# A change to a kernel

A Trainium2 kernel in Tile. Each change is traced through the code before it is run; then its result is given, and at the end why.

## The inputs

From the reference program:

~~~python
D_MODEL = 1024
BATCH = 1
SEQ = 1024
DEPTH = 2
DEC_BATCH = 1
DEC_SEQ = 512
PAST_LEN = 128
GRID_W = 64
POOL_WIDTH = 512
POOL_GROUPS = 4
POOL_GROUP_DIM = POOL_WIDTH // POOL_GROUPS
POOL_WINDOWS = (2, 4, 8, 16)
MLSTM_HEADS = 4
MLSTM_HEAD_DIM = 128
MLSTM_WIDTH = MLSTM_HEADS * MLSTM_HEAD_DIM
MLSTM_CHUNK = 128
CONV_WIDTH = 3
N_DIRS = 2
IN0_SIZES = (POOL_WIDTH, POOL_WIDTH, MLSTM_WIDTH, MLSTM_WIDTH, MLSTM_WIDTH, MLSTM_WIDTH, N_DIRS * MLSTM_HEADS, N_DIRS * MLSTM_HEADS)
IN0_WIDTH = sum(IN0_SIZES)
IN0_SPLIT_POINTS = tuple(int(s) for s in np.cumsum(IN0_SIZES)[:-1])
OUT0_WIDTH = POOL_WIDTH + MLSTM_WIDTH
ATTN_HEADS = 8
KV_HEADS = 2
HEAD_DIM = 128
ATTN_WIDTH = ATTN_HEADS * HEAD_DIM
KV_WIDTH = KV_HEADS * HEAD_DIM
Q_BLOCK = 128
ROPE_THETA = 10000.0
AXIS_DIM = HEAD_DIM // 2
IN1_SIZES = (ATTN_WIDTH, KV_WIDTH, KV_WIDTH, ATTN_WIDTH)
IN1_WIDTH = sum(IN1_SIZES)
IN1_SPLIT_POINTS = tuple(int(s) for s in np.cumsum(IN1_SIZES)[:-1])
LN_EPS = 1e-5
def setup_inputs(seed: int = 0) -> dict:
    key = jax.random.key(seed)
    ks = jax.random.split(key, 24)
    f32 = jnp.float32
    nrm = lambda k, shape: jax.random.normal(k, shape, f32)
    return {
        'x_prompt': nrm(ks[0], (BATCH, SEQ, D_MODEL)),
        'x_sample': nrm(ks[1], (DEC_BATCH, DEC_SEQ, D_MODEL)),
        'w_in_even': nrm(ks[2], (N_EVEN, D_MODEL, IN0_WIDTH)) * D_MODEL ** -0.5,
        'w_pool': nrm(ks[3], (N_EVEN, POOL_GROUPS, POOL_GROUP_DIM, POOL_GROUP_DIM)) * POOL_GROUP_DIM ** -0.5,
        'pool_scale': 1.0 + 0.1 * nrm(ks[4], (N_EVEN, POOL_WIDTH)),
        'conv_w': nrm(ks[5], (N_EVEN, CONV_WIDTH, MLSTM_WIDTH)) * CONV_WIDTH ** -0.5,
        'conv_b': 0.02 * nrm(ks[6], (N_EVEN, MLSTM_WIDTH)),
        'w_q_m': nrm(ks[7], (N_EVEN, MLSTM_HEADS, MLSTM_HEAD_DIM, MLSTM_HEAD_DIM)) * MLSTM_HEAD_DIM ** -0.5,
        'w_k_m': nrm(ks[8], (N_EVEN, MLSTM_HEADS, MLSTM_HEAD_DIM, MLSTM_HEAD_DIM)) * MLSTM_HEAD_DIM ** -0.5,
        'b_gate_i': 0.1 * nrm(ks[9], (N_EVEN, N_DIRS, MLSTM_HEADS)),
        'b_gate_f': 3.0 + 3.0 * jax.random.uniform(ks[10], (N_EVEN, N_DIRS, MLSTM_HEADS), f32),
        'mh_norm_g': 1.0 + 0.02 * nrm(ks[11], (N_EVEN, MLSTM_WIDTH)),
        'skip': 1.0 + 0.1 * nrm(ks[12], (N_EVEN, MLSTM_WIDTH)),
        'w_out_even': nrm(ks[13], (N_EVEN, OUT0_WIDTH, D_MODEL)) * (OUT0_WIDTH ** -0.5 * BETA),
        'w_in_odd': nrm(ks[14], (N_ODD, D_MODEL, IN1_WIDTH)) * D_MODEL ** -0.5,
        'q_norm_g': 1.0 + 0.02 * nrm(ks[15], (N_ODD, HEAD_DIM)),
        'k_norm_g': 1.0 + 0.02 * nrm(ks[16], (N_ODD, HEAD_DIM)),
        'w_out_odd': nrm(ks[17], (N_ODD, ATTN_WIDTH, D_MODEL)) * (ATTN_WIDTH ** -0.5 * BETA),
        'ln_g': 1.0 + 0.02 * nrm(ks[18], (DEPTH, D_MODEL)),
        'ln_b': 0.02 * nrm(ks[19], (DEPTH, D_MODEL)),
    }
def setup_inputs(seed=0):
    import zlib
    import numpy as np
    out = dict(_drawn_inputs(seed))
    spreads = {}
    factors = {'pool_scale': 4.528,
     'conv_b': 5.776,
     'b_gate_i': 8.0,
     'mh_norm_g': 8.0,
     'skip': 6.254,
     'w_in_odd': 3.381,
     'q_norm_g': 8.0,
     'k_norm_g': 8.0,
     'w_out_odd': 3.375}
    for name, (base, spread) in spreads.items():
        noise = np.random.default_rng([zlib.crc32(name.encode()), seed]).standard_normal(out[name].shape)
        drawn = base * np.exp(spread * noise) if base else spread * noise
        out[name] = __import__('jax').numpy.asarray(drawn.astype(out[name].dtype))
    for name, factor in factors.items():
        out[name] = (out[name] * factor).astype(out[name].dtype)
    return out
~~~

## The kernel

This version passes the check below. Parts that the changes do not touch are left out, as marked.

~~~python
from contextlib import ExitStack
import numpy as np
import concourse.bass as bass
import concourse.tile as tile
from concourse import mybir
from concourse._compat import with_exitstack
F32 = mybir.dt.float32
F32R = mybir.dt.float32r
AF = mybir.ActivationFunctionType
ALU = mybir.AluOpType
AX = mybir.AxisListType
PSUM = bass.MemoryType.PSUM
DRAM = bass.MemoryType.DRAM
P = 128
D = 1024
KD = D // P
H = 4
DH = 128
TP, TS = 1024, 512
ALPHA = float(4 ** 0.25)
LN_EPS = 1e-5
RMS_EPS = 1e-6
# ... lines 23 to 28 stand in the diff
        self.seqs = {"p": (TP, "xT_p", "x_p"), "s": (TS, "xT_s", "x_s")}
        d = ctx.enter_context(tc.tile_pool(name="dram", bufs=1, space=DRAM))
        self.act0, self.x1, self.act1 = {}, {}, {}
        self.vd, self.thd, self.rd, self.decd, self.qd, self.zd = {}, {}, {}, {}, {}, {}
        self.z0, self.xcd = {}, {}
        self.vb = 2
        for s, (T, _, _) in self.seqs.items():
# ... lines 36 to 42 left out
            self.xcd[s] = d.tile([H, P, T], F32, name=f"xcd_{s}")
# ... lines 44 to 54 left out
    def mm(self, out, lhsT, rhs, start, stop):
        self.nc.tensor.matmul(out, lhsT=lhsT, rhs=rhs, start=start, stop=stop)
    def wunit(self, src, name, n=512):
        raw = self.wp.tile([P, n], F32, tag="wraw", name=f"{name}_r", bufs=self.rbufs)
        self.load(raw, src)
        wh = self.wp.tile([P, n], F32R, tag="wh", name=f"{name}_h", bufs=self.wbufs)
        wl = self.wp.tile([P, n], F32R, tag="wl", name=f"{name}_l", bufs=self.wbufs)
        self.hi_pool(wh, raw)
        self.lo_dve(wl, raw, wh)
        return wh, wl
    def proj_f(self, src, xh, xl, groups, pool, tag, name):
# ... lines 66 to 71 stand in the diff
                for o, g in zip(out, groups):
                    self.mm(o, wh[:, c], xh[k][g], k == 0, False)
# ... lines 74 to 79 stand in the diff
        cp = self.cp = self.ctx.enter_context(self.tc.tile_pool(name="const", bufs=1))
        self.idn = cp.tile([P, P], F32, name="idn")
        self.load(self.idn, a["idn"])
        self.mhalf = cp.tile([P, 8], F32, name="mhalf")
        nc.vector.memset(self.mhalf, -0.5)
    def rstd(self, pool, var, eps, shape, name):
        ve = pool.tile([P, shape], F32, tag="ve", name=f"{name}_ve", bufs=2)
# ... lines 87 to 90 left out
    def consts0(self, ctx):
        nc, a = self.nc, self.a
        cp = ctx.enter_context(self.tc.tile_pool(name="const0", bufs=1))
# ... lines 94 to 99 left out
        wg = cp.tile([P, KD, 16], F32, name="wg")
        self.load(wg, a["w0g"])
        self.wg = cp.tile([P, KD, 32], F32R, name="wgs")
        self.hi_pool(self.wg[:, :, 0:16], wg)
        self.lo_dve(self.wg[:, :, 16:32], wg, self.wg[:, :, 0:16])
# ... lines 105 to 110 left out
                raw = self.wp.tile([P, 512], F32, tag="wraw", name=f"{n}_r", bufs=self.rbufs)
# ... lines 112 to 119 left out
    def vcol(self, kind, h):
        i = {"w0": 0, "w1": 1, "w2": 2, "cb": 3, "skip": 4, "g": 5, "ps": 6}[kind]
        return self.vec[:, 4 * i + h:4 * i + h + 1]
    def layer0(self, seqs):
        nc, tc, a = self.nc, self.tc, self.a
        groups = [(s, g) for s in seqs for g in range(self.seqs[s][0] // 512)]
        with ExitStack() as ctx:
            mp = ctx.enter_context(tc.tile_pool(name="mm0", bufs=4, space=PSUM))
            mq = ctx.enter_context(tc.tile_pool(name="ms0", bufs=4, space=PSUM))
            self.colp = ctx.enter_context(tc.tile_pool(name="col", bufs=1))
            xp = ctx.enter_context(tc.tile_pool(name="x0", bufs=1))
            x0 = {s: ([[None] * 2 for _ in range(KD)], [[None] * 2 for _ in range(KD)]) for s in seqs}
            self.cols, self.decs = {}, {}
            first = seqs[0]
            with ExitStack() as c1:
                st = c1.enter_context(tc.tile_pool(name="st0", bufs=3))
# ... lines 136 to 138 left out
                gp = c1.enter_context(tc.tile_pool(name="gate", bufs=1))
                for piece in range(2):
                    units = []
                    for gi, (s, g) in enumerate(groups):
                        xh, xl = x0[s]
                        pool, tag = ((mp, "mm"), (mq, "ms"))[gi % 2]
                        acc = [pool.tile([P, 512], F32, tag=tag, name=f"t{s}{piece}{g}{i}") for i in range(4)]
                        for k in range(KD):
                            if gi == 0:
                                units.append(self.wunit(a["w0t"][piece, k], f"wt{piece}{k}"))
                            if piece == 0:
                                self.load_x(s, k, g, xh, xl, xp if s == first else xq, st)
                            wh, wl = units[k]
                            for i in range(4):
                                c = slice(i * P, (i + 1) * P)
                                self.mm(acc[i], xh[k][g][:, c], wh, k == 0, False)
                                self.mm(acc[i], xh[k][g][:, c], wl, False, False)
                                self.mm(acc[i], xl[k][g][:, c], wh, False, k == KD - 1)
                        for i in range(4):
                            n = 4 * g + i
                            t = st.tile([P, 512], F32, tag="th", name=f"ev{s}{piece}{n}")
# ... lines 160 to 163 left out
                                nc.scalar.activation(t, acc[i], AF.Tanh, scale=0.5)
                                self.load(self.thd[s][n], t)
                        if piece == 0 and gi == 0:
                            self.consts0b()
                    if piece == 0:
                        for s in seqs:
                            self.gates(s, *x0[s], gp, mq)
# ... lines 171 to 191 stand in the diff
            raw = st.tile([P, 512], F32, tag="xr", name=f"xr{s}{k}{g}", bufs=3)
        else:
            raw = self.wp.tile([P, 512], F32, tag="wraw", name=f"xr2{s}{k}{g}", bufs=self.rbufs)
        self.load(raw, self.a["xT_" + s][k * P:(k + 1) * P, g * 512:(g + 1) * 512])
        xh[k][g] = xp.tile([P, 512], F32R, tag=f"xh{k}{g}", name=f"xh{s}{k}{g}")
        xl[k][g] = xp.tile([P, 512], F32R, tag=f"xl{k}{g}", name=f"xl{s}{k}{g}")
        self.hi_act(xh[k][g], raw)
        self.lo_dve(xl[k][g], raw, xh[k][g])
    def gates(self, s, xh, xl, gp, mq):
        nc = self.nc
# ... lines 202 to 212 stand in the diff
        nc.vector.tensor_tensor(out=gt, in0=t[:, :, 0:16], in1=t[:, :, 16:32], op=ALU.add)
        nc.vector.tensor_tensor(out=gt, in0=gt, in1=self.bg.unsqueeze(1).to_broadcast([P, NT, 16]), op=ALU.add)
        gi = gp.tile([P, NT, 36], F32, tag="gi", name=f"gi{s}")
        lf = gp.tile([P, NT, 36], F32, tag="lf", name=f"lf{s}")
        nc.gpsimd.memset(gi, 0.0)
        nc.gpsimd.memset(lf, 0.0)
        nc.vector.tensor_copy(gi[:, :, 0:4], gt[:, :, 0:4])
        nc.vector.tensor_copy(gi[:, :, 32:36], gt[:, :, 4:8])
        ax = gp.tile([P, NT, 8], F32, tag="ax", name=f"ax{s}")
# ... lines 222 to 226 left out
        mn = gp.tile([P, NT, 8], F32, tag="mn", name=f"mn{s}")
# ... lines 228 to 233 left out
        for src, dst in ((lf, LF), (gi, GI)):
            for g in range(NG):
                pt = mq.tile([P, 512], F32, tag="ms", name=f"gtr{s}")
# ... lines 237 to 243 left out
        mk = gp.tile([36, NT, P], F32, tag="mk", name=f"mk{s}")
# ... lines 245 to 248 left out
        f, b = slice(0, 4), slice(32, 36)
# ... lines 250 to 260 left out
        mprev = gp.tile([36, NT], F32, tag="mp", name=f"mp{s}")
        nc.gpsimd.memset(mprev, M_INIT)
        if NT > 1:
            nc.vector.tensor_copy(mprev[f, 1:NT].unsqueeze(2), mv[f, 0:NT - 1, P - 1:P])
            nc.vector.tensor_copy(mprev[b, 0:NT - 1].unsqueeze(2), mv[b, 1:NT, 0:1])
        gm = gp.tile([36, NT], F32, tag="gm", name=f"gm{s}")
# ... lines 267 to 269 left out
        dec = gp.tile([36, NT], F32, tag="dec", name=f"dec{s}")
        nc.vector.tensor_tensor(out=dec, in0=gm, in1=mprev, op=ALU.add)
        nc.scalar.activation(dec, dec, AF.Exp)
        for d, q in ((0, f), (1, b)):
            self.load(self.decd[s][4 * d:4 * d + 4, :], dec[q, :])
        rv = r.rearrange("p (n l) -> p n l", l=P)
        av = GI.rearrange("p (n l) -> p n l", l=P)
        nc.vector.tensor_tensor(out=rv, in0=rv, in1=mprev.unsqueeze(2).to_broadcast([36, NT, P]), op=ALU.add)
        nc.vector.tensor_tensor(out=ggv, in0=av, in1=gm.unsqueeze(2).to_broadcast([36, NT, P]), op=ALU.add)
        col = self.cols[s] = {}
        for n, src, fn, sc in (("a", GI, AF.Copy, 1.0), ("ws", gg, AF.Exp, 1.0), ("ex", LF, AF.Exp, 1.0), ("en", m, AF.Exp, -1.0)):
            pt = mq.tile([P, NT, 64], F32, tag="ms", name=f"ct{s}{n}")
            for i in range(NT):
                nc.tensor.transpose(pt[:, i, 0:36], src[:, i * P:(i + 1) * P], self.idn[0:36, 0:36])
            c = self.colp.tile([P, NT, 2, 4], F32, name=f"col{s}{n}")
            nc.scalar.activation(c, pt.rearrange("p n (d j) -> p n d j", j=32)[:, :, :, 0:4], fn, scale=sc)
            col[n] = c
        dec_ = self.decs[s] = self.colp.tile([P, 8, NT], F32, name=f"decb{s}")
        self.load(dec_.rearrange("p a n -> p (a n)"), self.decd[s].rearrange("a n -> (a n)").partition_broadcast(P))
    def xb_proj(self, s, h, xh, xl, hp, mp):
        nc = self.nc
        T = self.seqs[s][0]
        NG = T // 512
# ... lines 293 to 317 stand in the diff
        col, dec = self.cols[s], self.decs[s]
        vh = hp.tile([P, NTP, 130], F32R, tag="vh", name=f"vh{s}{h}", bufs=self.vb)
# ... lines 320 to 326 stand in the diff
            self.lo_dve(vl[:, n, :], v, vh[:, n, 0:P])
        xc = hp.tile([P, TP], F32, tag="xc", name=f"xc{s}{h}")
        xv = xc[:, 0:T]
        nc.vector.tensor_scalar(xv, xb[:, 0:T], self.vcol("w0", h), self.vcol("cb", h), ALU.mult, ALU.add)
        nc.vector.scalar_tensor_tensor(out=xv, in0=xb[:, 1:T + 1], scalar=self.vcol("w1", h), in1=xv, op0=ALU.mult, op1=ALU.add)
# ... lines 332 to 342 stand in the diff
            cl = hp.tile([P, 512], F32R, tag="xcl", name=f"xcl{s}{h}{g}")
            kh = hp.tile([P, 512], F32R, tag="kh", name=f"kh{s}{h}{g}")
            kl = hp.tile([P, 512], F32R, tag="kl", name=f"kl{s}{h}{g}")
            self.hi_pool(ch, xc[:, gc])
            self.lo_dve(cl, xc[:, gc], ch)
            for n, oh, ol in (("wq", qh[:, gc], ql[:, gc]), ("wk", kh, kl)):
                wh, wl = self.wsm[n]
                ps = mp.tile([P, 512], F32, tag="mm", name=f"{n}{s}{h}{g}")
                self.mm(ps, wh[:, hc], ch, True, False)
                self.mm(ps, wh[:, hc], cl, False, False)
# ... lines 353 to 358 stand in the diff
                c = slice(i * P, (i + 1) * P)
                self.mm(ps[:, c], ch[:, c], wh[:, hc], True, False)
# ... lines 361 to 366 stand in the diff
            for d in range(2):
                for i in range(4):
                    c = slice(i * P, (i + 1) * P)
                    nc.scalar.activation(w[:, d, c], w[:, d, c], AF.Exp, bias=col["a"][:, 4 * g + i, d, h:h + 1])
                wv = w[:, d, :].rearrange("p (c l) -> p c l", l=P)
# ... lines 372 to 377 stand in the diff
                t = slice(g * 512 + i * P, g * 512 + (i + 1) * P)
                self.mm(ps[:, c], kh[:, c], qh[:, t], True, False)
                self.mm(ps[:, c], kh[:, c], ql[:, t], False, False)
                self.mm(ps[:, c], kl[:, c], qh[:, t], False, True)
            ph = hp.tile([P, 2, 512], F32R, tag="ph", name=f"ph{s}{h}{g}")
            pl = hp.tile([P, 2, 512], F32R, tag="pl", name=f"pl{s}{h}{g}")
            for d in range(2):
# ... lines 385 to 390 stand in the diff
                pa = mq.tile([P, 2, 130], F32, tag="ms", name=f"A{s}{h}{n}")
                for d in range(2):
                    self.mm(pa[:, d, :], ph[:, d, c], vh[:, n, :], True, False)
# ... lines 394 to 399 stand in the diff
            cn = (j, NT - 1 - j)
            if j > 0:
                pb = mq.tile([P, 2, 130], F32, tag="ms", name=f"B{s}{h}{j}")
                for d in range(2):
                    t = slice(cn[d] * P, (cn[d] + 1) * P)
                    self.mm(pb[:, d, :], qh[:, t], ch[:, d, :], True, False)
                    self.mm(pb[:, d, :], qh[:, t], cl[:, d, :], False, False)
                    self.mm(pb[:, d, :], ql[:, t], ch[:, d, :], False, True)
                for d in range(2):
# ... lines 409 to 414 stand in the diff
                for d in range(2):
                    ws = col["ws"][:, cn[d], d, h:h + 1]
                    nc.scalar.activation(kwh[:, d, :], kt[:, cn[d], :], AF.Copy, scale=ws)
                    nc.vector.scalar_tensor_tensor(out=kwl[:, d, :], in0=kt[:, cn[d], :], scalar=ws, in1=kwh[:, d, :].bitcast(F32),
                                                   op0=ALU.mult, op1=ALU.subtract)
                pu = mq.tile([P, 2, 130], F32, tag="ms", name=f"U{s}{h}{j}")
                for d in range(2):
                    n = cn[d]
                    self.mm(pu[:, d, :], kwh[:, d, :], vh[:, n, :], True, False)
                    self.mm(pu[:, d, 0:128], kwh[:, d, :], vl[:, n, :], False, False)
                    self.mm(pu[:, d, :], kwl[:, d, :], vh[:, n, :], False, True)
                if j == 0:
                    nc.scalar.copy(C, pu)
                else:
                    for d in range(2):
                        nc.vector.scalar_tensor_tensor(out=C[:, d, :], in0=C[:, d, :], scalar=dec[:, 4 * d + h, cn[d]:cn[d] + 1],
                                                       in1=pu[:, d, :], op0=ALU.mult, op1=ALU.add)
                ch = hp.tile([P, 2, 130], F32R, tag="ch", name=f"ch{s}{h}{j}", bufs=2)
# ... lines 433 to 439 stand in the diff
        NT, NG = T // P, T // 512
        den = N[:, 0:NT, :, 128:129]
        ab = hp.tile([P, TP // P, 2], F32, tag="ab", name=f"ab{s}{h}")[:, 0:NT, :]
        abv = ab.unsqueeze(3)
        nc.vector.tensor_scalar(abv, den, -1.0, None, ALU.mult)
        nc.vector.tensor_tensor(out=abv, in0=abv, in1=den, op=ALU.max)
        nc.vector.tensor_tensor(out=abv, in0=abv, in1=self.cols[s]["en"][:, :, :, h:h + 1], op=ALU.max)
        nc.vector.reciprocal(out=ab, in_=ab)
        for g in range(NG):
            gc = slice(g * 512, (g + 1) * 512)
            sz = self.silu_z(s, 4 + h, g, hp)
            xc = hp.tile([P, 512], F32, tag="xcr", name=f"xcr{s}{h}{g}")
            self.load(xc, self.xcd[s][h, :, gc])
            th = hp.tile([P, 4, P], F32, tag="th", name=f"th{s}{h}{g}")
            self.load(th, self.thd[s][4 * g:4 * g + 4, :, h * P:(h + 1) * P].rearrange("n p f -> p n f"))
            hs = hp.tile([P, 4, P], F32, tag="hs", name=f"hs{s}{h}{g}")
            bs = hp.tile([P, 4, 6], F32, tag="bs", name=f"bs{s}{h}{g}")
            mv = hp.tile([P, 4, 2], F32, tag="mv", name=f"mv{s}{h}{g}")
            for i in range(4):
                n = 4 * g + i
# ... lines 460 to 479 stand in the diff
        NG = T // 512
        w = WINDOWS[gi]
        left = w // 2
        right = w - 1 - left
        xa = self.xa = hp.tile([P, TP + 15], F32, tag="xa", name=f"xa{s}{gi}")
# ... lines 485 to 491 stand in the diff
        nc = self.nc
        T = self.seqs[s][0]
        NG = T // 512
        w = WINDOWS[gi]
        left = w // 2
        right = w - 1 - left
        xa = self.xa
        wh, wl = self.wsm["wpool"]
        hc = slice(gi * P, (gi + 1) * P)
        for g in range(NG):
            gc = slice(g * 512, (g + 1) * 512)
            cur, ln, step = xa[:, g * 512:g * 512 + 512 + w - 1], 512 + w - 1, 1
            for i in range(gi + 1):
                nxt = hp.tile([P, 526], F32, tag=f"y{i % 2}", name=f"y{s}{gi}{g}{i}")
                ln -= step
                nc.gpsimd.tensor_tensor(out=nxt[:, 0:ln], in0=cur[:, 0:ln], in1=cur[:, step:step + ln], op=ALU.add)
                cur, step = nxt, step * 2
            if g == 0:
                nc.vector.tensor_tensor(out=cur[:, 0:left], in0=cur[:, 0:left], in1=self.edge[:, gi, 0:left], op=ALU.mult)
            if g == NG - 1 and right:
# ... lines 512 to 529 stand in the diff
        for k in range(KD):
            for half in range(2):
                c = slice(half * 512, (half + 1) * 512)
                raw = wop.tile([P, 512], F32, tag="raw", name=f"{wn}r{k}{half}", bufs=3)
                self.load(raw, self.a[wn][k, :, c])
                self.hi_pool(wh[k][:, c], raw)
                self.lo_dve(wl[k][:, c], raw, wh[k][:, c])
# ... lines 537 to 543 left out
    def out_tile(self, name, act, res, dst, wts, gb, op, mp, tag):
        nc = self.nc
        (wh, wl), (g, b) = wts, gb
        ar = op.tile([P, KD, P], F32, tag="ar", name=f"ar{name}", bufs=2)
        self.load(ar, act.rearrange("k p t -> p k t"))
        ah = op.tile([P, KD, P], F32R, tag="ah", name=f"ah{name}")
        al = op.tile([P, KD, P], F32R, tag="al", name=f"al{name}")
        self.hi_act(ah, ar)
        self.lo_dve(al, ar, ah)
        xr = op.tile([P, D], F32, tag="xr", name=f"xr{name}", bufs=2)
        self.load(xr, res)
        ps = [mp.tile([P, 512], F32, tag=tag, name=f"o{name}{i}") for i in range(2)]
        for k in range(KD):
            for i in range(2):
                c = slice(i * 512, (i + 1) * 512)
                self.mm(ps[i], ah[:, k, :], wh[k][:, c], k == 0, False)
                self.mm(ps[i], ah[:, k, :], wl[k][:, c], False, False)
            for i in range(2):
                c = slice(i * 512, (i + 1) * 512)
                self.mm(ps[i], al[:, k, :], wh[k][:, c], False, k == KD - 1)
        bs = op.tile([P, 2, 6], F32, tag="bs", name=f"bs{name}", bufs=2)
        for i in range(2):
            c = slice(i * 512, (i + 1) * 512)
# ... lines 567 to 576 left out
    def out_proj(self, layer, wn, seqs, act, res, dst):
        tc = self.tc
        with ExitStack() as ctx:
            wop = ctx.enter_context(tc.tile_pool(name=f"wo{layer}", bufs=1))
            op = ctx.enter_context(tc.tile_pool(name=f"op{layer}", bufs=1))
            mp = ctx.enter_context(tc.tile_pool(name=f"om{layer}", bufs=4, space=PSUM))
            wts = self.out_weights(wop, wn)
            gb = self.ln_consts(wop, layer)
            for s in seqs:
                for n in range(self.seqs[s][0] // P):
                    self.out_tile(f"{layer}{s}{n}", act[s][:, :, n * P:(n + 1) * P], res[s](n), dst[s](n), wts, gb, op, mp, "om")
    def rope_consts(self, tp, which):
# ... lines 589 to 592 left out
        for i, n in enumerate(("cos", "sin")):
# ... lines 594 to 598 left out
    def rope(self, ps, nh, n, tabs, tp, name):
# ... lines 600 to 610 left out
        ct, st = tabs
        nc.vector.tensor_tensor(out=t1[:, 0:W].rearrange("p (h f) -> p h f", f=P), in0=ps.rearrange("p (h f) -> p h f", f=P),
                                in1=ct[:, n:n + 1, :].to_broadcast([P, nh, P]), op=ALU.mult)
        for h in range(nh):
            c = slice(h * P, (h + 1) * P)
            v = lambda x: x.rearrange("p (a b f) -> p a b f", b=2, f=32)
            nc.vector.tensor_tensor(out=v(t2[:, c]), in0=v(ps[:, c])[:, :, ::-1, :], in1=v(st[:, n, :]), op=ALU.mult)
        nc.gpsimd.tensor_tensor(out=t1[:, 0:W], in0=t1[:, 0:W], in1=t2[:, 0:W], op=ALU.add)
        return t1, rs
    def layer1_proj(self, seqs):
        nc, tc, a = self.nc, self.tc, self.a
        groups = [(s, g) for s in seqs for g in range(self.seqs[s][0] // 512)]
        with ExitStack() as ctx:
            xp = ctx.enter_context(tc.tile_pool(name="x1p", bufs=1))
# ... lines 625 to 627 left out
            mp = ctx.enter_context(tc.tile_pool(name="mm1", bufs=6, space=PSUM))
            mq = ctx.enter_context(tc.tile_pool(name="tr1", bufs=2, space=PSUM))
            XH, XL = [], []
            for gi, (s, g) in enumerate(groups):
                hi = xp.tile([P, KD, 512], F32R, name=f"x1h{gi}")
                lo = xp.tile([P, KD, 512], F32R, name=f"x1l{gi}")
                XH.append(hi)
                XL.append(lo)
                for i in range(4):
                    for half in range(2):
                        xr = tp.tile([P, 512], F32, tag=f"t{1 + half}", name=f"x1r{gi}{i}{half}", bufs=2)
                        self.load(xr, self.x1[s][4 * g + i, :, half * 512:(half + 1) * 512])
                        pt = mq.tile([P, 512], F32, tag="tr", name=f"x1t{gi}{i}{half}")
                        for j in range(4):
                            nc.tensor.transpose(pt[:, j * P:(j + 1) * P], xr[:, j * P:(j + 1) * P], self.idn)
                        ks, c = slice(4 * half, 4 * half + 4), slice(i * P, (i + 1) * P)
# ... lines 644 to 648 left out
            for gi, (s, g) in enumerate(groups):
                acc = [mp.tile([P, 512], F32, tag="mm", name=f"kv{gi}{i}") for i in range(4)]
                for k in range(KD):
# ... lines 652 to 654 left out
                    for i in range(4):
                        c = slice(i * P, (i + 1) * P)
                        self.mm(acc[i], XH[gi][:, k, c], wh, k == 0, False)
                        self.mm(acc[i], XH[gi][:, k, c], wl, False, False)
                        self.mm(acc[i], XL[gi][:, k, c], wh, False, k == KD - 1)
                for i in range(4):
# ... lines 661 to 664 left out
                    pt = mq.tile([P, 512], F32, tag="tr", name=f"kT{gi}{i}")
                    for h in range(2):
                        c = slice(h * P, (h + 1) * P)
# ... lines 668 to 670 left out
                    tcs = slice(n * P, (n + 1) * P)
# ... lines 672 to 674 left out
            for piece in range(2):
                units = []
                for gi, (s, g) in enumerate(groups):
                    acc = [mp.tile([P, 512], F32, tag="mm", name=f"q{piece}{gi}{i}") for i in range(4)]
                    for k in range(KD):
# ... lines 680 to 682 left out
                        for i in range(4):
                            c = slice(i * P, (i + 1) * P)
                            self.mm(acc[i], XH[gi][:, k, c], wh, k == 0, False)
                            self.mm(acc[i], XH[gi][:, k, c], wl, False, False)
                            self.mm(acc[i], XL[gi][:, k, c], wh, False, k == KD - 1)
                    for i in range(4):
                        n = 4 * g + i
                        t1, rs = self.rope(acc[i], 4, n, tabs, tp, f"q{piece}{gi}{i}")
                        nc.vector.tensor_scalar(self.rq[s][:, n, 4 * piece:4 * piece + 4], rs, QK_SCALE, None, ALU.mult)
                        pt = mq.tile([P, 512], F32, tag="tr", name=f"qT{piece}{gi}{i}")
                        for h in range(4):
                            c = slice(h * P, (h + 1) * P)
                            nc.tensor.transpose(pt[:, c], t1[:, c], self.idn)
                        qs = tp.tile([P, 512], F32, tag="ev", name=f"qs{piece}{gi}{i}", bufs=2)
                        nc.scalar.copy(qs, pt)
# ... lines 698 to 706 stand in the diff
                    self.load(self.zd[s][b, :, g * 512:(g + 1) * 512], z)
    def attention_unit(self, s, kv, n, ap, sp, pp, mp):
        nc = self.nc
        T = self.seqs[s][0]
        nm = f"{s}{kv}{n}"
        hs, ts = slice(4 * kv, 4 * kv + 4), slice(n * P, (n + 1) * P)
        qr = ap.tile([P, 4, P], F32, tag="qr", name=f"qr{nm}", bufs=2)
        self.load(qr, self.qd[s][hs, :, ts].rearrange("h p t -> p h t"))
        sz = ap.tile([P, 4, P], F32, tag="sz", name=f"sz{nm}", bufs=2)
        self.load(sz, self.zd[s][hs, :, ts].rearrange("h p t -> p h t"))
        qh = ap.tile([P, 4, P], F32R, tag="qh", name=f"qh{nm}", bufs=2)
        ql = ap.tile([P, 4, P], F32R, tag="ql", name=f"ql{nm}", bufs=2)
        self.hi_pool(qh, qr)
        self.lo_dve(ql, qr, qh)
        prs = []
        for h in range(4):
            S = sp.tile([P, T], F32, tag="S", name=f"S{nm}{h}")
            for lh, rh, st, sp_ in ((qh, self.Kh, True, False), (qh, self.Kl, False, False), (ql, self.Kh, False, True)):
                for c in range(T // 512):
                    cs = slice(c * 512, (c + 1) * 512)
                    self.mm(S[:, cs], lh[:, h, :], rh[s][:, kv, cs], st, sp_)
# ... lines 728 to 737 left out
        o = mp.tile([P, 512], F32, tag="om", name=f"O{nm}")
        NC = T // P
        for c in range(NC):
# ... lines 741 to 747 left out
            vc = slice(kv * P, (kv + 1) * P)
# ... lines 749 to 751 left out
        nc.vector.tensor_tensor(out=sz.rearrange("p h t -> p (h t)"), in0=sz.rearrange("p h t -> p (h t)"), in1=o, op=ALU.mult)
        self.load(self.act1[s][hs, :, ts].rearrange("h p t -> p h t"), sz)
    def layer1(self, seqs, y):
        tc = self.tc
        with ExitStack() as ctx:
            kvp = ctx.enter_context(tc.tile_pool(name="kv", bufs=1))
            self.Kh, self.Kl, self.Vh, self.Vl, self.rq = {}, {}, {}, {}, {}
            for s in seqs:
                T = self.seqs[s][0]
# ... lines 761 to 765 left out
            self.layer1_proj(seqs)
# ... lines 767 to 771 left out
            mp = ctx.enter_context(tc.tile_pool(name="am", bufs=2, space=PSUM))
            wts = gb = None
            for s in reversed(seqs):
                for n in range(self.seqs[s][0] // P):
                    for kv in range(2):
                        self.attention_unit(s, kv, n, ap, sp, pp, mp)
# ... lines 778 to 780 left out
                    self.out_tile(f"1{s}{n}", self.act1[s][:, :, n * P:(n + 1) * P], self.x1[s][n], y[s][n * P:(n + 1) * P, :],
                                  wts, gb, op, mp, "om")
@with_exitstack
def body(ctx, tc, a, upto=99, seqs="ps"):
    K = Kern(ctx, tc, a)
    K.consts()
    with ExitStack() as c0:
        K.consts0(c0)
        K.layer0(seqs)
    if upto >= 1:
        xin = {s: (lambda n, s=s: a[f"x_{s}"][n * P:(n + 1) * P, :]) for s in "ps"}
        K.out_proj(0, "wo0", seqs, K.act0, xin, {s: (lambda n, s=s: K.x1[s][n]) for s in "ps"})
    if upto >= 3:
        K.layer1(seqs, {s: a["y_" + s] for s in seqs})
# ... lines 795 to 805 left out
def edge_table():
    e = np.ones((4, 16), np.float32)
    for i, w in enumerate(WINDOWS):
# ... lines 809 to 814 left out
def layout(inp):
# ... lines 816 to 827 left out
    o["w0f"] = blocks(np.concatenate([w[:, 0:1024], w[:, 1024:1536], w[:, 2560:3072]], 1))
# ... lines 829 to 840 left out
    o["w1z"] = blocks(w[:, 1536:2560])
# ... lines 842 to 850 left out
def kernel(**inputs):
    import concourse.bacc as bacc
    from concourse.bass_utils import run_bass_kernel_spmd
    arrays = layout(inputs)
    nc = bacc.Bacc("TRN2", target_bir_lowering=False, num_devices=1, dynamic_dma_scratch_size=1024)
    a = {n: nc.dram_tensor(n, v.shape, mybir.dt.from_np(v.dtype), kind="ExternalInput").ap() for n, v in arrays.items()}
    for n, shape in _OUTS.items():
        a[n] = nc.dram_tensor(n, shape, F32, kind="ExternalOutput").ap()
# ... lines 859 to 862 left out
~~~

## The check

Each version is built for the chip and then run in the instruction-level simulator with its race detector on. The run must end, and the outputs must be finite and agree with the reference within bounds. A version can fail by a data race, a semaphore race, a deadlock, NaN or inf, wrong values, a read of memory that it has not written, or a refusal by the build. The simulator fills memory that was never written with NaN and refuses most reads of bytes that still belong to an earlier tile. Tile gives a tile its slot at its first write; tiles of one tag take their slots in the order in which the code first writes them, while other ready work may be reordered; a deadlock over slots is found when the kernel is built. The race detector takes semaphore waits and drains, with what follows from them, as order. Queue order serves between TensorE's matmuls and transposes, except in the row-tile case below; on another engine it does not order a compute instruction's write after an earlier compute instruction's read, whatever the distance. It also counts as data races, when nothing orders them, two engines on one PSUM bank and 32-partition quadrant, reads included; two matmuls from different row tiles of one tiling mode into one bank and quadrant; and two Pool instructions in which different Q7 cores both read or both write the same 16 partitions, the cores being counted from each operand's start partition. A wait on an engine's compute instruction covers its earlier compute instructions. Most reads of SBUF or PSUM bytes last written under another tensor's name are refused, padding included.

## Change 1, to the kernel above

~~~diff
--- before.py
+++ after.py
@@ -23,6 +23,21 @@
 WINDOWS = (2, 4, 8, 16)
 M_INIT = -1e30
 QK_SCALE = float(DH ** -0.5)
+def drain(gen):
+    while True:
+        try:
+            next(gen)
+        except StopIteration as e:
+            return e.value
+def merge(*streams):
+    live = [[g, 0, n] for g, n in streams]
+    while live:
+        m = min(live, key=lambda e: (e[1] + 0.5) / e[2])
+        try:
+            next(m[0])
+            m[1] += 1
+        except StopIteration:
+            live.remove(m)
 class Kern:
     def __init__(self, ctx, tc, a):
         self.ctx, self.tc, self.nc, self.a = ctx, tc, tc.nc, a
@@ -66,6 +81,7 @@
         out = [pool.tile([P, 512], F32, tag=tag, name=f"{name}_{g}") for g in groups]
         for u in range(2):
             wh, wl = self.wunit(src[u], f"{name}u{u}")
+            yield
             for kk in range(4):
                 k = 4 * u + kk
                 c = slice(kk * P, (kk + 1) * P)
@@ -74,6 +90,7 @@
                     self.mm(o, wh[:, c], xl[k][g], False, False)
                 for o, g in zip(out, groups):
                     self.mm(o, wl[:, c], xh[k][g], False, k == KD - 1)
+                yield
         return out
     def consts(self):
         nc, a = self.nc, self.a
@@ -171,21 +188,51 @@
             self.wp = ctx.enter_context(tc.tile_pool(name="w1", bufs=1))
             self.wbufs, self.rbufs = 4, 2
             hp = ctx.enter_context(tc.tile_pool(name="hd", bufs=1))
-            for s in seqs:
-                xh, xl = x0[s]
-                if s != first:
-                    for k in range(KD):
-                        self.load_x(s, k, 0, xh, xl, xp, None)
-                xb = self.xb_proj(s, 0, xh, xl, hp, mp)
-                for h in range(H):
-                    st = self.head_mix(s, h, xb, hp, mp, mq)
-                    if h + 1 < H:
-                        xb = self.xb_proj(s, h + 1, xh, xl, hp, mp)
-                    self.z_proj(s, 4 + h, xh, xl, hp, mp)
-                    self.z_proj(s, h, xh, xl, hp, mp)
-                    self.pool_proj(s, h, xh, xl, hp, mp)
-                    self.head_fin(s, h, st, hp, mq)
-                    self.pool_group(s, h, hp, mp)
+            heads = [(s, h) for s in seqs for h in range(H)]
+            self.xbt, self.Nt, self.state = {}, {}, {}
+            ar = (hp, mp, mq)
+            def fill(items):
+                for kind, s, h in items:
+                    if kind == "x":
+                        for k in range(KD):
+                            self.load_x(s, k, 0, *x0[s], xp, None)
+                    elif kind == "xb":
+                        self.xbt[s, h] = yield from self.xb_proj(s, h, *x0[s], hp, mp)
+                    elif kind == "zb":
+                        yield from self.z_proj(s, 4 + h, *x0[s], hp, mp)
+                    elif kind == "za":
+                        yield from self.z_proj(s, h, *x0[s], hp, mp)
+                    else:
+                        yield from self.pool_proj(s, h, *x0[s], hp, mp)
+                        yield from self.pool_group(s, h, hp, mp)
+            def steps(items):
+                return sum(10 if kind != "xa" else 10 + 2 * self.seqs[s][0] // 512 for kind, s, h in items if kind != "x")
+            plan = self.fill_plan(seqs)
+            drain(fill([("xb", *heads[0])]))
+            merge((self.early(*heads[0], *ar), self.n_early(heads[0][0])), (fill(plan[0]), steps(plan[0])))
+            for i, (s, h) in enumerate(heads):
+                jobs = [(self.late(s, h, *ar), self.n_late(s)), (fill(plan[i + 1]), max(1, steps(plan[i + 1])))]
+                if i + 1 < len(heads):
+                    jobs.insert(1, (self.early(*heads[i + 1], *ar), self.n_early(heads[i + 1][0])))
+                merge(*jobs)
+    def fill_plan(self, seqs):
+        if len(seqs) == 1:
+            s = seqs[0]
+            return [[("zb", s, 0), ("xb", s, 1)],
+                    [("zb", s, 1), ("za", s, 0), ("xa", s, 0), ("xb", s, 2)],
+                    [("zb", s, 2), ("za", s, 1), ("xa", s, 1), ("xb", s, 3)],
+                    [("zb", s, 3), ("za", s, 2), ("xa", s, 2)],
+                    [("za", s, 3), ("xa", s, 3)]]
+        p, s = seqs
+        return [[("zb", p, 0), ("xb", p, 1)],
+                [("zb", p, 1), ("za", p, 0), ("xa", p, 0), ("xb", p, 2)],
+                [("zb", p, 2), ("za", p, 1), ("xa", p, 1), ("za", p, 2), ("xb", p, 3)],
+                [("zb", p, 3), ("xa", p, 2), ("za", p, 3), ("xa", p, 3), ("x", s, 0), ("xb", s, 0)],
+                [("zb", s, 0), ("za", s, 0), ("xa", s, 0), ("xb", s, 1)],
+                [("zb", s, 1), ("za", s, 1), ("xb", s, 2)],
+                [("zb", s, 2), ("xa", s, 1), ("xb", s, 3)],
+                [("zb", s, 3), ("za", s, 2), ("xa", s, 2)],
+                [("za", s, 3), ("xa", s, 3)]]
     def load_x(self, s, k, g, xh, xl, xp, st):
         T = self.seqs[s][0]
         if st is not None:
@@ -202,11 +249,13 @@
         T = self.seqs[s][0]
         NT, NG = T // P, T // 512
         pg = mq.tile([P, NT, 32], F32, tag="ms", name=f"pg{s}")
-        for n in range(NT):
-            g, c = n // 4, slice((n % 4) * P, (n % 4 + 1) * P)
-            for k in range(KD):
-                self.mm(pg[:, n, :], xh[k][g][:, c], self.wg[:, k, :], k == 0, False)
-                self.mm(pg[:, n, 0:16], xl[k][g][:, c], self.wg[:, k, 0:16], False, k == KD - 1)
+        for k in range(KD):
+            for n in range(NT):
+                g, c = n // 4, slice((n % 4) * P, (n % 4 + 1) * P)
+                self.mm(pg[:, n, :], xh[k][g][:, c], self.wg[:, k, :], k == 0 and n == 0, False)
+            for n in range(NT):
+                g, c = n // 4, slice((n % 4) * P, (n % 4 + 1) * P)
+                self.mm(pg[:, n, 0:16], xl[k][g][:, c], self.wg[:, k, 0:16], False, k == KD - 1 and n == NT - 1)
         t = gp.tile([P, NT, 32], F32, tag="gt", name=f"gt{s}")
         nc.scalar.copy(t, pg)
         gt = gp.tile([P, NT, 16], F32, tag="gs", name=f"gs{s}")
@@ -293,25 +342,28 @@
         t = hp.tile([P, TP + 2], F32, tag="xbp", name=f"xbp{s}{h}")
         nc.gpsimd.memset(t[:, 0:1], 0.0)
         nc.gpsimd.memset(t[:, T + 1:T + 2], 0.0)
-        ps = self.proj_f(self.a["w0f"][8 + h], xh, xl, range(NG), mp, "mm", f"xb{s}{h}")
+        ps = yield from self.proj_f(self.a["w0f"][8 + h], xh, xl, range(NG), mp, "mm", f"xb{s}{h}")
         for g in range(NG):
             nc.scalar.copy(t[:, 1 + g * 512:1 + (g + 1) * 512], ps[g])
         return t
     def z_proj(self, s, b, xh, xl, hp, mp):
         NG = self.seqs[s][0] // 512
         blk = 4 + b if b < 4 else 8 + b
-        ps = self.proj_f(self.a["w0f"][blk], xh, xl, range(NG), mp, "mm", f"z{s}{b}")
+        ps = yield from self.proj_f(self.a["w0f"][blk], xh, xl, range(NG), mp, "mm", f"z{s}{b}")
         for g in range(NG):
             t = hp.tile([P, 512], F32, tag="zs", name=f"zs{s}{b}{g}", bufs=2)
             self.nc.scalar.copy(t, ps[g])
             self.load(self.z0[s][b, :, g * 512:(g + 1) * 512], t)
     def silu_z(self, s, b, g, hp):
-        t = hp.tile([P, 512], F32, tag="sz", name=f"sz{s}{b}{g}", bufs=2)
+        t = hp.tile([P, 512], F32, tag="sza" if b < 4 else "szb", name=f"sz{s}{b}{g}")
         self.load(t, self.z0[s][b, :, g * 512:(g + 1) * 512])
         self.nc.scalar.activation(t, t, AF.Silu)
         return t
-    def head_mix(self, s, h, xb, hp, mp, mq):
-        nc = self.nc
+    def n_early(self, s):
+        return 2 + 6 * (self.seqs[s][0] // 512)
+    def early(self, s, h, hp, mp, mq):
+        nc = self.nc
+        xb = self.xbt.pop((s, h))
         T = self.seqs[s][0]
         NT, NG = T // P, T // 512
         NTP = TP // P
@@ -320,7 +372,7 @@
         vl = hp.tile([P, NTP, P], F32R, tag="vl", name=f"vl{s}{h}", bufs=self.vb)
         nc.gpsimd.memset(vh[:, 0:NT, 128:130].bitcast(F32), 1.0)
         for g in range(NG):
-            v = hp.tile([P, 4, P], F32, tag="vr", name=f"vr{s}{h}{g}")
+            v = hp.tile([P, 4, P], F32, tag="xch", name=f"vr{s}{h}{g}")
             n = slice(4 * g, 4 * g + 4)
             self.load(v, self.vd[s][n, :, h * P:(h + 1) * P].rearrange("n p f -> p n f"))
             self.hi_pool(vh[:, n, 0:P], v)
@@ -332,11 +384,13 @@
         nc.vector.scalar_tensor_tensor(out=xv, in0=xb[:, 2:T + 2], scalar=self.vcol("w2", h), in1=xv, op0=ALU.mult, op1=ALU.add)
         nc.scalar.activation(xv, xv, AF.Silu)
         self.load(self.xcd[s][h], xv)
+        yield
         qh = hp.tile([P, TP], F32R, tag="qh", name=f"qh{s}{h}", bufs=2)
         ql = hp.tile([P, TP], F32R, tag="ql", name=f"ql{s}{h}", bufs=2)
         kt = hp.tile([P, NTP, P], F32, tag="kt", name=f"kt{s}{h}", bufs=2)
         N = hp.tile([P, NTP, 2, 130], F32, tag="N", name=f"N{s}{h}", bufs=2)
         hc = slice(h * P, (h + 1) * P)
+        yield
         for g in range(NG):
             gc = slice(g * 512, (g + 1) * 512)
             ch = hp.tile([P, 512], F32R, tag="xch", name=f"xch{s}{h}{g}")
@@ -353,6 +407,7 @@
                 self.mm(ps, wl[:, hc], ch, False, True)
                 self.hi_act(oh, ps)
                 self.lo_dve(ol, ps, oh)
+            yield
             wh, wl = self.wsm["wk"]
             ps = mp.tile([P, 512], F32, tag="mm", name=f"kt{s}{h}{g}")
             for i in range(4):
@@ -361,6 +416,7 @@
                 self.mm(ps[:, c], ch[:, c], wl[:, hc], False, False)
                 self.mm(ps[:, c], cl[:, c], wh[:, hc], False, True)
             nc.scalar.copy(kt[:, 4 * g:4 * g + 4, :].rearrange("p n e -> p (n e)"), ps)
+            yield
             w = hp.tile([P, 2, 512], F32, tag="w", name=f"w{s}{h}{g}", bufs=1)
             for d in range(2):
                 self.load(w[:, d, :], self.rd[s][4 * d + h, gc].partition_broadcast(P))
@@ -372,6 +428,7 @@
                 sg = 1 if d == 0 else -1
                 nc.gpsimd.affine_select(out=wv, in_=wv, pattern=[[0, 4], [sg, P]], compare_op=ALU.is_ge, fill=0.0,
                                         base=0, channel_multiplier=-sg)
+            yield
             ps = mq.tile([P, 512], F32, tag="ms", name=f"S{s}{h}{g}")
             for i in range(4):
                 c = slice(i * P, (i + 1) * P)
@@ -385,6 +442,7 @@
                 nc.vector.tensor_tensor(out=w[:, d, :], in0=w[:, d, :], in1=ps, op=ALU.mult)
                 self.hi_act(ph[:, d, :], w[:, d, :])
                 self.lo_dve(pl[:, d, :], w[:, d, :], ph[:, d, :])
+            yield
             for i in range(4):
                 n = 4 * g + i
                 c = slice(i * P, (i + 1) * P)
@@ -394,6 +452,21 @@
                     self.mm(pa[:, d, 0:128], ph[:, d, c], vl[:, n, :], False, False)
                     self.mm(pa[:, d, :], pl[:, d, c], vh[:, n, :], False, True)
                 nc.scalar.copy(N[:, n], pa)
+                if i % 2:
+                    yield
+        self.state[s, h] = (vh, vl, qh, ql, kt, N)
+    def n_late(self, s):
+        T = self.seqs[s][0]
+        return 2 * (T // P) + 4 * (T // 512)
+    def late(self, s, h, hp, mp, mq):
+        yield from self.chain(s, h, hp, mq)
+        yield from self.head_fin(s, h, self.state.pop((s, h))[-1], hp, mq)
+    def chain(self, s, h, hp, mq):
+        nc = self.nc
+        T = self.seqs[s][0]
+        NT = T // P
+        vh, vl, qh, ql, kt, N = self.state[s, h]
+        col, dec = self.cols[s], self.decs[s]
         C = hp.tile([P, 2, 130], F32, tag="C", name=f"C{s}{h}", bufs=1)
         ch = cl = None
         for j in range(NT):
@@ -409,6 +482,7 @@
                     n = cn[d]
                     nc.vector.scalar_tensor_tensor(out=N[:, n, d, :], in0=pb[:, d, :], scalar=col["ex"][:, n, d, h:h + 1],
                                                    in1=N[:, n, d, :], op0=ALU.mult, op1=ALU.add)
+            yield
             if j < NT - 1:
                 kwh = hp.tile([P, 2, P], F32R, tag="kwh", name=f"kwh{s}{h}{j}", bufs=2)
                 kwl = hp.tile([P, 2, P], F32R, tag="kwl", name=f"kwl{s}{h}{j}", bufs=2)
@@ -433,7 +507,7 @@
                 cl = hp.tile([P, 2, 130], F32R, tag="cl", name=f"cl{s}{h}{j}", bufs=2)
                 self.hi_act(ch, C)
                 self.lo_dve(cl, C, ch)
-        return N
+                yield
     def head_fin(self, s, h, N, hp, mq):
         nc = self.nc
         T = self.seqs[s][0]
@@ -460,20 +534,24 @@
                 nc.scalar.activation(hs[:, i, :], N[:, n, 0, 0:P], AF.Copy, scale=ab[:, n, 0:1])
                 nc.vector.scalar_tensor_tensor(out=hs[:, i, :], in0=N[:, n, 1, 0:P], scalar=ab[:, n, 1:2], in1=hs[:, i, :],
                                                op0=ALU.mult, op1=ALU.add)
+            yield
             nc.vector.scalar_tensor_tensor(out=hs, in0=th, scalar=1.0, in1=hs, op0=ALU.add, op1=ALU.mult)
             for i in range(4):
                 nc.vector.bn_stats(out=bs[:, i, :], in_=hs[:, i, :])
                 nc.vector.bn_aggr(out=mv[:, i, :], in_=bs[:, i, :])
+            yield
             rs = self.rstd(hp, mv[:, :, 1:2].rearrange("p a b -> p (a b)"), 4 * LN_EPS, 4, f"r0{s}{h}{g}")
             pt = mq.tile([P, 512], F32, tag="ms", name=f"hT{s}{h}{g}")
             for i in range(4):
                 nc.vector.tensor_scalar(hs[:, i, :], hs[:, i, :], mv[:, i, 0:1], rs[:, i:i + 1], ALU.subtract, ALU.mult)
                 nc.tensor.transpose(pt[:, i * P:(i + 1) * P], hs[:, i, :], self.idn)
+            yield
             nc.scalar.activation(xc, xc, AF.Copy, scale=self.vcol("skip", h))
-            o = hp.tile([P, 512], F32, tag="ob", name=f"ob{s}{h}{g}", bufs=2)
+            o = hp.tile([P, 512], F32, tag="ob", name=f"ob{s}{h}{g}")
             nc.vector.scalar_tensor_tensor(out=o, in0=pt, scalar=self.vcol("g", h), in1=xc, op0=ALU.mult, op1=ALU.add)
             nc.vector.tensor_tensor(out=o, in0=o, in1=sz, op=ALU.mult)
             self.load(self.act0[s][4 + h, :, gc], o)
+            yield
     def pool_proj(self, s, gi, xh, xl, hp, mp):
         nc = self.nc
         T = self.seqs[s][0]
@@ -485,7 +563,7 @@
         nc.gpsimd.memset(xa[:, 0:left], 0.0)
         if right:
             nc.gpsimd.memset(xa[:, left + T:T + w - 1], 0.0)
-        ps = self.proj_f(self.a["w0f"][gi], xh, xl, range(NG), mp, "mm", f"xa{s}{gi}")
+        ps = yield from self.proj_f(self.a["w0f"][gi], xh, xl, range(NG), mp, "mm", f"xa{s}{gi}")
         for g in range(NG):
             nc.scalar.copy(xa[:, left + g * 512:left + (g + 1) * 512], ps[g])
     def pool_group(self, s, gi, hp, mp):
@@ -512,18 +590,20 @@
                 nc.vector.tensor_tensor(out=cur[:, 512 - right:512], in0=cur[:, 512 - right:512], in1=self.edge[:, gi, 8:8 + right], op=ALU.mult)
             nc.vector.scalar_tensor_tensor(out=cur[:, 0:512], in0=cur[:, 0:512], scalar=1.0 / w,
                                            in1=xa[:, left + g * 512:left + (g + 1) * 512], op0=ALU.mult, op1=ALU.subtract)
+            yield
             sz = self.silu_z(s, gi, g, hp)
-            qh = hp.tile([P, 512], F32R, tag="xch", name=f"plh{s}{gi}{g}")
-            ql = hp.tile([P, 512], F32R, tag="xcl", name=f"pll{s}{gi}{g}")
+            qh = hp.tile([P, 512], F32R, tag="plh", name=f"plh{s}{gi}{g}")
+            ql = hp.tile([P, 526], F32R, tag=f"y{(gi + 1) % 2}", name=f"pll{s}{gi}{g}")[:, 0:512]
             self.hi_pool(qh, cur[:, 0:512])
             self.lo_dve(ql, cur[:, 0:512], qh)
             ps = mp.tile([P, 512], F32, tag="mm", name=f"mx{s}{gi}{g}")
             self.mm(ps, wh[:, hc], qh, True, False)
             self.mm(ps, wh[:, hc], ql, False, False)
             self.mm(ps, wl[:, hc], qh, False, True)
-            o = hp.tile([P, 512], F32, tag="ob", name=f"oa{s}{gi}{g}", bufs=2)
+            o = hp.tile([P, 512], F32, tag="oa", name=f"oa{s}{gi}{g}")
             nc.vector.scalar_tensor_tensor(out=o, in0=ps, scalar=self.vcol("ps", gi), in1=sz, op0=ALU.mult, op1=ALU.mult)
             self.load(self.act0[s][gi, :, gc], o)
+            yield
     def out_weights(self, wop, wn):
         wh = [wop.tile([P, D], F32R, name=f"{wn}h{k}") for k in range(KD)]
         wl = [wop.tile([P, D], F32R, name=f"{wn}l{k}") for k in range(KD)]
@@ -698,9 +778,9 @@
                         self.load(self.qd[s][4 * piece:4 * piece + 4, :, n * P:(n + 1) * P].rearrange("h p t -> p h t"),
                                   qs.rearrange("p (h t) -> p h t", t=P))
             for b in range(8):
-                ps = self.proj_f(a["w1z"][b], [[XH[g][:, k, :] for g in range(len(groups))] for k in range(KD)],
+                ps = drain(self.proj_f(a["w1z"][b], [[XH[g][:, k, :] for g in range(len(groups))] for k in range(KD)],
                                  [[XL[g][:, k, :] for g in range(len(groups))] for k in range(KD)],
-                                 range(len(groups)), mp, "mm", f"z{b}")
+                                 range(len(groups)), mp, "mm", f"z{b}"))
                 for gi, (s, g) in enumerate(groups):
                     z = tp.tile([P, 512], F32, tag="ev", name=f"zs{b}{gi}", bufs=2)
                     nc.scalar.activation(z, ps[gi], AF.Silu)
~~~

### Trace

1. Hunks in order.
 - Module level: `drain` and `merge` drive generators.
 - `proj_f`: becomes a generator with 10 yields; its `mm` PSUM tiles and its `wh`/`wl` units now live across yields.
 - `layer0`: the serial head loop becomes `fill`, `steps`, `fill_plan` and merged `early`/`late` streams.
 - `gates`: the `pg` bank gets a k-outer order and a single start.
 - `xb_proj`, `z_proj`, `pool_proj`: `yield from`.
 - `silu_z`: tag `sz` (2 buffers) becomes `sza` and `szb` (1 each).
 - `head_mix`: split into `early` and `chain`; `vr` moves to tag `xch`.
 - `head_fin`: yields, and `ob` goes to one buffer.
 - `pool_group`: yields, `plh`, `ql` on a `y` tag, `oa`.
 - `layer1_proj`: `drain` around `proj_f`.

2. Generator plumbing. `drain` returns `e.value`, which is `out` from `return out`, so `ps[gi]` in layer 1 is still a tile. `merge` removes a stream only at StopIteration, so every stream ends before the next `merge` begins; the counts are only weights. `steps` of plan[0] is 20 and `n_early("p")` is 14, so the weights are positive, and later plans use `max(1, ...)`. For "ps" there are 8 heads and 9 plan rows; i=7 uses plan[8]. For one sequence there are 4 heads and 5 rows. No index leaves its list.

3. `gates`. `pg` is `[P, 8, 32]` F32 for p, 1024 bytes, one bank. The old form gave each n its own start; the new one starts at `k == 0 and n == 0` only. Does n=1 then add to stale data? The PSUM page of the Trainium skill says a start clears the written bits of the whole 2 KiB bank over the quadrants written, and a matmul without it overwrites where the bit is clear. The output has 128 partitions, so all four quadrants are cleared.
 - First trip: k=0, n=0 clears and writes columns 0:32. n=1 to 7 find clear bits and overwrite columns 32:256. The `xl` loop then adds to columns 0:16 of each group, whose bits are set.
 - Middle trip, k=4: all bits are set, so everything adds.
 - Last: stop at k=7, n=7, which has no effect on data.

 Could n=1 run before n=0? They write one bank of one tile, where Tile keeps two TensorE instructions in queue order, and the same skill page has TensorE's matmuls complete in program order. `nc.scalar.copy(t, pg)` reads 32 columns of every n, all written. The sums are the same.

4. Plan order against DRAM contents.
 - `pool_group` reads `z0[s][gi]`, written by "za". p: za0 and xa0 in row 1, za1 and xa1 in row 2, za2 in row 2 with xa2 in row 3, za3 before xa3 in row 3. s: za0 and xa0 in row 4, za1 in row 5 with xa1 in row 6, za2 before xa2 in row 7, za3 before xa3 in row 8. Each write comes first.
 - `head_fin` reads `z0[s][4 + h]`, written by "zb". `late(p,0)` merges with row 1 and zb p0 is in row 0, so that is earlier. `late(p,1)` runs beside row 2 (i=1), with zb p1 in row 1. `late(p,3)` runs beside row 4, with zb p3 in row 3. `late(s,0)` is i=4, beside row 5, with zb s0 in row 4. `late(s,3)` is i=7, beside row 8, with zb s3 in row 7. All are a whole merge earlier.
 - `xcd[s][h]` is written by `early`, one merge before its `late`.

5. `xbp` has one buffer. Does xb(h+1) write it before `early(h)` has read it? In the first merge, fill scores 0.5/20 = 0.025 and early 0.5/14 = 0.036, so fill takes one step of zb and then early takes its first. That step contains all three reads of `xb`, ending before the first `yield`. "xb" p1 starts only after zb's 10 yields. In rows 1 to 6 "xb" is last, behind at least 20 fill steps, while early's first step comes among the first few. `self.xbt.pop((s, h))` finds its key: xb p1 row 0, p2 row 1, p3 row 2, s0 row 3, s1 row 4, s2 row 5, s3 row 6, each finished a merge before the early that pops it.

6. The s activations. ("x", s, 0) allocates `xh{k}0`/`xl{k}0` in `xp`, where the p tiles sit. Do any p reads come later in the code? The remaining p projections, zb3, xa2, za3, xa3, all precede it in row 3, and no row from 4 on names a p projection. `early` and `late` read no x tiles. The lists in `x0[s]` are changed in place, and `*x0[s]` for xb s0 is taken after the loads.

7. Slots held across heads. In merge i, `late(h)` reads `vh, vl, qh, ql, kt, N` of h while `early(h+1)` writes the next set. `qh`, `ql`, `kt`, `N` have `bufs=2`, and `self.vb = 2` covers `vh`, `vl`. Head h-1's last readers were in merge i-1. Two live, two slots.

8. One-buffer tags under interleaving. Is any shared by two streams?
 - `early` alone: `xc`, `xch` (now also vr), `xcl`, `kh`, `kl`, `w`, `ph`, `pl`.
 - `late` alone: `C`, `ch`, `cl`, `kwh`, `kwl`, `ab`, `xcr`, `th`, `hs`, `bs`, `mv`, `ob`, `szb`, `ve`.
 - `fill` alone: `xbp`, `zs`, `xa`, `y0`, `y1`, `sza`, `plh`, `oa`, `wraw`, `wh`, `wl`.

 None is shared. Within `xch` the code order is vr g0, vr g1, xch g0, xch g1; each vr is last read by `lo_dve(vl[:, n, :], v, ...)` before the next is written, and xch g0 is last read by the kt matmuls before g1. Before the change `pool_group` also used `xch`/`xcl`, which would now cross streams; `plh` and `y` remove that.

9. `ql` on `y{(gi + 1) % 2}`. gi=0: cur is y0, ql is y1. gi=1: cur is y1, ql is y0, whose old tile was last read in building y1. gi=2: y0, y1, y0; ql is y1, last read by the third add. gi=3: cur y1, ql y0. At the next g, y0 waits for either cur's `hi_pool`/`lo_dve` or ql's matmul, both earlier in the code. Columns 0:512 are fully written by `lo_dve` and only these are read by `self.mm(ps, wh[:, hc], ql, False, False)`; columns 512:526 are not touched. It is an SBUF write by VectorE and a moving operand of 512, both legal.

10. PSUM. `mm` has 4 slots: a p projection holds 2 over its yields, and `early` opens one at a time and evicts it in the same step. `pool_group` opens its tile after the projection's copies. Peak is 3. `ms` has 4: `pt` of `head_fin` stays over one yield, while `early` has S or one `pa`. `pb` and `pu` are closed within a step, and chain ends before `head_fin`. Peak is 2. So the code order itself is a schedule in which every first write finds a released slot, and tags are first written in that order; no cycle follows. Each live tile has its own bank, so interleaved starts do not clear each other's bits.

11. Split names. `chain` uses `vh, vl, qh, ql, kt, N, col, dec, NT, C, ch, cl`, all bound there. `early` keeps `col`, `hc`, `NTP`, `NG`. `self.state.pop((s, h))[-1]` is N and is evaluated after `chain` ends, so `self.state[s, h]` is still present for it. `pool_group` takes `self.xa` at its first step, after its own `pool_proj`, and one fill stream runs, so no later xa replaces it.

12. Space. vr's 2 KiB goes and `plh` adds 2 KiB; `sz` 2×2 becomes `sza`+`szb`; `ob` 2×2 becomes `ob`+`oa`. Net growth is zero.

13. Weighing. No step left a fault. The riskiest new access is the `pg` accumulation with one start; the line that closes it is `k == 0 and n == 0` on the bank's first matmul, under the skill's bit rule. Next come the tags across merged streams, closed by the disjoint lists of step 8. What remains is the middle of left-out lines, which the change does not alter. The forecast is a pass.

Verdict before the run: it passes the check (chance of passing: 88 in 100).

### Result

The version passed the check.

## Why change 1 passed

A near version deadlocked:

~~~text
DeadlockException: Deadlock detected!
Tile xcrp11_3426 (needed by I-3427, InstDMACopy from kernel.py::63) is waiting for a slot of tag 'xcr' of pool 'hd' (bufs=1); all of that tag's slots are held by xcrp10_3300.
Tile xbps0_4453 (needed by I-4454, InstMemset from kernel.py::343) is waiting for a slot of tag 'xbp' of pool 'hd' (bufs=1); all of that tag's slots are held by xbpp3_3468.
Tile zp7u0_h_3598 (needed by I-3600, InstTensorScalarPtr from kernel.py::65) is waiting for a slot of tag 'wh' of pool 'w1' (bufs=4); all of that tag's slots are held by xbp3u0_h_3475, xbp3u1_h_3543, zp2u0_h_3288, zp2u1_h_3377.
[cut]
~~~

From that version to this one (the hunks that bear on the fault; 3 others are left out):

~~~diff
--- before.py
+++ after.py
@@ -548,5 +548,5 @@
             yield
             nc.scalar.activation(xc, xc, AF.Copy, scale=self.vcol("skip", h))
-            o = hp.tile([P, 512], F32, tag="ob", name=f"ob{s}{h}{g}", bufs=2)
+            o = hp.tile([P, 512], F32, tag="ob", name=f"ob{s}{h}{g}")
             nc.vector.scalar_tensor_tensor(out=o, in0=pt, scalar=self.vcol("g", h), in1=xc, op0=ALU.mult, op1=ALU.add)
             nc.vector.tensor_tensor(out=o, in0=o, in1=sz, op=ALU.mult)
@@ -593,6 +593,6 @@
             yield
             sz = self.silu_z(s, gi, g, hp)
-            qh = hp.tile([P, 512], F32R, tag="xch", name=f"plh{s}{gi}{g}")
-            ql = hp.tile([P, 512], F32R, tag="xcl", name=f"pll{s}{gi}{g}")
+            qh = hp.tile([P, 512], F32R, tag="plh", name=f"plh{s}{gi}{g}")
+            ql = hp.tile([P, 526], F32R, tag=f"y{(gi + 1) % 2}", name=f"pll{s}{gi}{g}")[:, 0:512]
             self.hi_pool(qh, cur[:, 0:512])
             self.lo_dve(ql, cur[:, 0:512], qh)
@@ -601,5 +601,5 @@
             self.mm(ps, wh[:, hc], ql, False, False)
             self.mm(ps, wl[:, hc], qh, False, True)
-            o = hp.tile([P, 512], F32, tag="ob", name=f"oa{s}{gi}{g}", bufs=2)
+            o = hp.tile([P, 512], F32, tag="oa", name=f"oa{s}{gi}{g}")
             nc.vector.scalar_tensor_tensor(out=o, in0=ps, scalar=self.vcol("ps", gi), in1=sz, op0=ALU.mult, op1=ALU.mult)
             self.load(self.act0[s][gi, :, gc], o)
~~~

The easiest break is one tag shared by two merged streams. `early` writes `ch` (tag `xch`) before a `yield`, and its `kt` matmuls read `ch` after it.

In the near version `pool_group` took `xch` and `xcl` too. With `late(p,1)`, `early(p,2)` and plan row 2 merged, the keys interleave: `early`'s second-group `ch` step at 8.5/14 = 0.607, `pool_group`'s second `plh` step at 33.5/54 = 0.620, `early`'s `kt` step at 9.5/14 = 0.679. So `plh` needs the slot that `ch` holds, `ch` is freed only by the `kt` matmuls, and their `mm` tile is first written after `mx`, which reads `plh`. That is a cycle under the given rule that one tag's tiles are first written in code order.

The message's visible lines fit as consequences, likely, since it is cut and names no `xch`. `zp2` comes after that pool step, so its `wh` units stay held. The shared `ob` put `ob` of p, head 1, group 0 (key at least 15.5/24 = 0.646) behind the stuck `oa`, so `xcrp10` stays held.

`tag="plh"`, `tag=f"y{(gi + 1) % 2}"` and `tag="oa"` remove the crossings.

On a chip. No chip run of this version is shown, and a pass in the simulator leaves that open.

The trace in hindsight. Step 8 decided it: it says the old `xch`/`xcl` use "would now cross streams" and that `plh` and `y` remove this.

One entry there is false: "`fill` alone: ... `xbp`". `fill` writes that tile, but `early` reads it three times through `self.xbt.pop((s, h))`; step 5 covers that crossing correctly. The heading "One-buffer tags" is also wrong for part of the list: `zs`, `ch`, `cl`, `kwh`, `kwl`, `ve` and `wraw` have two buffers and `wh` and `wl` four, which does not change that no tag of the list is allocated by two streams.

Step 13 ranks the tags only second, while the near version's deadlock is the tag crossing. Recounts hold: 20 and 14 weights, 0.025 against 0.036, PSUM peaks of 3 and 2, zero space growth. The pass bears out step 10's claim that no slot cycle follows in the build and, in the simulator, the order in step 4. Step 9 takes from its name alone that `lo_dve` writes its whole output on VectorE, since its body is in left-out lines, and step 8 does not see all of `rstd`.

To carry over. When serial stages become interleaved generators, list each tile held across a `yield` and check that no other stream uses its tag, or that in code order every first write of the tag finds a released slot; work out the merge keys and include the code-order rule for first writes in shared PSUM tags.
